# A change to a kernel

A Trainium2 kernel in raw Bass. Each change is traced through the code before it is run; then its result is given, and at the end why.

## The inputs

From the reference program:

~~~python
D_MODEL = 1024
BATCH = 1
SEQ = 256
DEPTH = 2
CHUNK = 64
Q_BLOCK = 128
HEAD_DIM = 64
EPS = 1e-6
NEG_INF = -1e30
A_HEADS = 8
A_KV_HEADS = 2
A_GROUP = A_HEADS // A_KV_HEADS
A_WINDOW = 128
A_WIN_CHUNKS = A_WINDOW // CHUNK
B_HEADS = 8
IDX_HEADS = 8
IDX_DIM = 32
TOPK_MAX = 256
C_HEADS = 8
C_Q_LORA = 384
C_KV_LORA = 256
C_NOPE = 64
C_ROPE = 32
C_V = 64
ROPE_BASE = 10000.0
NUM_BUCKETS = 32
MAX_DISTANCE = 128
N_BRANCH = 3
BRANCH_W = A_HEADS * HEAD_DIM
XA_HEADS = 4
XA_HEAD_DIM = D_MODEL // XA_HEADS
N_MEM = 256
D_FF = 3584
N_EXPERTS = 8
TOP_K_EXPERTS = 2
IN_SPLITS = (A_HEADS * HEAD_DIM, A_KV_HEADS * HEAD_DIM, A_KV_HEADS * HEAD_DIM,
             B_HEADS * HEAD_DIM, HEAD_DIM, HEAD_DIM,
             IDX_HEADS * IDX_DIM, IDX_DIM, IDX_HEADS,
             C_Q_LORA, C_KV_LORA, C_ROPE,
             N_BRANCH * D_MODEL)
IN_COLS = sum(IN_SPLITS)
kernel_name = "chunk_causal_hybrid_gated_mixers_moe"
~~~

The reference program's inputs, by name, type and shape:

~~~text
x: float32 [1, 256, 1024]
mem: float32 [1, 256, 1024]
rel_bias: float32 [32, 16]
norm_mix: float32 [2, 1024]
w_in: float32 [2, 1024, 5448]
sinks: float32 [2, 8]
mla_q_norm: float32 [2, 384]
mla_kv_norm: float32 [2, 256]
mla_w_uq: float32 [2, 384, 768]
mla_w_ukv: float32 [2, 256, 1024]
w_branch: float32 [2, 3, 512, 1024]
w_out: float32 [2, 1024, 1024]
norm_xa: float32 [2, 1024]
norm_mem: float32 [2, 1024]
xa_wq: float32 [2, 1024, 1024]
xa_wkv: float32 [2, 1024, 2048]
xa_wo: float32 [2, 1024, 1024]
norm_ffn: float32 [2, 1024]
ffn_w_gu: float32 [1, 1024, 7168]
ffn_w_down: float32 [1, 3584, 1024]
moe_w_router: float32 [1, 1024, 8]
moe_b_router: float32 [1, 8]
moe_w_gu: float32 [1, 8, 1024, 7168]
moe_w_down: float32 [1, 8, 3584, 1024]
final_norm: float32 [1024]
~~~

## The kernel

This version passes the check below. Parts that the changes do not touch are left out, as marked.

~~~python
from contextlib import ExitStack, contextmanager
import numpy as np
import concourse.bass as bass
from concourse import mybir
F32 = mybir.dt.float32
F32R = mybir.dt.float32r
I32 = mybir.dt.int32
ALU = mybir.AluOpType
ACT = mybir.ActivationFunctionType
AX = mybir.AxisListType
P = 128
S = 256
NT = S // P
D = 1024
# ... lines 15 to 26 left out
F = 3584
E = 8
# ... lines 29 to 35 left out
RAW = 2048
PIECE_SLOTS = 4
PIECE = 1024
UNITS = F // 512 * 6
# ... lines 40 to 45 stand in the diff
    c[:, C_IOTA:C_IOTA + P] = np.arange(P)[None, :]
    c[:, C_TRI:C_TRI + P] = np.arange(P)[:, None] < np.arange(P)[None, :]
    c[:, C_ONES:C_ONES + P] = 1.0
    inv = np.float32(10000.0) ** (-np.arange(0, C_ROPE, 2, dtype=np.float32) / np.float32(C_ROPE))
    ang = np.arange(S, dtype=np.float32)[:, None] * inv[None, :].astype(np.float32)
    for t in range(NT):
# ... lines 52 to 57 stand in the diff
    nf = np.maximum(n, 1).astype(np.float32)
    scaled = np.log(nf / np.float32(exact)) / np.float32(np.log(128 / exact)) * np.float32(half - exact)
    large = np.minimum(exact + scaled.astype(np.int32), half - 1)
    bucket = np.where(rel > 0, half, 0) + np.where(n < exact, n, large)
    onehot = (np.arange(BUCKETS)[:, None] == bucket[None, :]).astype(np.float32)
    return c, onehot
class Tally:
    def __init__(self, nc, ctx, known):
        self.nc, self.ctx, self.known = nc, ctx, known
        self.total, self.steps, self.per_trip = {}, {}, {}
# ... lines 68 to 73 left out
        self.total[s] = 0
        self.names[s] = name
        return s
    def mark(self, sem, *step, by=1):
        self.total[sem] += by
        self.last = (self.names[sem], self.total[sem], self.loop)
        if step:
            self.steps[step] = self.last
        return by
    def same(self, *step):
        self.steps[step] = self.last
# ... lines 85 to 87 left out
    def at(self, *step):
        if self.known is None:
            return 1
        name, value, loop = self.known[0][step]
        if loop is None or loop != self.loop:
            return value
        return (self.pair if name in self.by_pair else self.i) * self.known[1][(loop, name)] + value
    @contextmanager
    def perhaps(self):
        after = dict(self.total)
        yield
        self.total = after
    def previous(self, *step):
        if self.known is None:
            return 1
        name, value, loop = self.known[0][step]
        per_trip = self.known[1][(loop, name)]
        return self.i * per_trip + (value - per_trip)
    def final(self, *step):
        if self.known is None:
            return 1
        name, value, loop = self.known[0][step]
        return value + (self.known[2][loop] - 1) * self.known[1][(loop, name)]
    @contextmanager
    def trips(self, eng, loop, n):
        before = dict(self.total)
# ... lines 114 to 118 left out
        for sem in self.total:
# ... lines 120 to 124 left out
    def pairs(self, eng, loop, n):
        before = dict(self.total)
# ... lines 127 to 132 left out
        for sem in self.total:
# ... lines 134 to 137 left out
class Columns:
    def __init__(self, name, source, rows, col, width, number, unit0, piece0):
        self.name, self.width, self.number = name, width, number
# ... lines 141 to 144 left out
        self.units, self.pieces = [], []
        for k0 in range(0, kt, per_unit):
            ku = min(per_unit, kt - k0)
# ... lines 148 to 154 left out
    blocks, units, pieces, order = {}, [], [], []
    segments = []
    number = 0
    def product(l, name, source, rows, col, cols, step=512):
# ... lines 159 to 193 left out
BLOCKS = [(c, min(WIDE, F - c)) for c in range(0, F, WIDE)]
def mixer_stream(gu, down):
    out = []
    def columns(name, col, width, first):
        ku = RAW // width
        for k in range(0, KD, ku):
            out.append((name, gu, P * k, ku, first + col, width))
    def down_units(col, width):
        for row in range(col, col + width, 256):
            out.append(("D", down, row, 2, 0, D))
    for j, (col, width) in enumerate(BLOCKS):
# ... lines 205 to 210 left out
def trunk(nc, a, out, consts, onehot, known):
    with ExitStack() as ctx:
        tally = Tally(nc, ctx, known)
        mark, same, now, at, previous, final = tally.mark, tally.same, tally.now, tally.at, tally.previous, tally.final
        blocks, units, pieces, order, segments = plan(a)
        room = [nc.sbuf_base if not callable(nc.sbuf_base) else nc.sbuf_base()]
        room[0] = (room[0] + 31) // 32 * 32
        def place(name, shape, dt=F32, offset=None):
            size = int(np.prod(shape[1:])) * 4
            if offset is None:
                offset = room[0]
                room[0] += (size + 31) // 32 * 32
            return nc.alloc_sbuf_tensor_at(name, shape, dt, offset=offset)
# ... lines 224 to 227 left out
        region = room[0]
# ... lines 229 to 232 left out
        biasA_at = room[0]
        biasA = place("biasA", [P, A_H, S])
        biasB = place("biasB", [P, B_H, S])
        cst = place("cst", [P, N_CONST])
# ... lines 237 to 243 left out
        K1 = 1024
# ... lines 245 to 305 left out
        tab = place("tab", [P, 2, E + 2, 4], offset=region + 27 * K1)
        cur = place("cur", [P, 2, 4], offset=region + 27 * K1 + 512)
        gate_back = place("gate_back", [P, 2], offset=region + 27 * K1 + 576)
        rt = place("rt", [P, 12, NT, E], offset=region + 28 * K1)
        r_raw = place("r_raw", [P, KD, E], offset=region + 29 * K1)
        r_hi = place("r_hi", [P, KD, E], F32R, offset=region + 29 * K1 + 256)
        r_lo = place("r_lo", [P, KD, E], F32R, offset=region + 29 * K1 + 512)
# ... lines 313 to 318 stand in the diff
        raw_loaded = [sem(f"raw{i}_loaded") for i in range(RAW_SLOTS)]
        gain_loaded = [sem(f"gain{i}_loaded") for i in range(2)]
        bank_full = [sem(f"bank{b}_full") for b in range(8)]
        act_freed = [sem(f"bank{b}_freed_by_act") for b in range(8)]
        dve_freed = [sem(f"bank{b}_freed_by_dve") for b in range(8)]
        freed = (act_freed, dve_freed)
        bias_stored = sem("bias_stored")
        bias_loaded = sem("bias_loaded")
        choice_ready = sem("choice_ready")
# ... lines 328 to 333 stand in the diff
        tally.by_pair.update(("gather_full", "gather_high", "gather_low", "xg_moved", "xg_moved_low"))
        half_ready = sem("half_ready")
# ... lines 336 to 350 left out
        piece_used = sem("piece_used")
# ... lines 352 to 364 left out
        vector_step = sem("vector_step")
        y_high = sem("y_high")
        x_loaded = [sem(f"x{q}_loaded") for q in range(2)]
        ident_loaded = sem("ident_loaded")
        first_gain_loaded = sem("first_gain_loaded")
        xg_moved = sem("xg_moved")
# ... lines 371 to 387 stand in the diff
        for blk in order:
            for p_, (u, *_) in enumerate(blk.pieces):
                last_piece[u] = blk.piece0 + p_
        for u0, p0, trips in segments:
            for m in range(UNITS * trips):
                last_piece[u0 + m] = p0 + 2 * m + 1
        class Splitter:
            def __init__(self, eng, high):
                self.eng, self.high, self.next = eng, high, 0
            def one(self, p, unit, off, size):
                slot, ps = unit % RAW_SLOTS, p % PIECE_SLOTS
                src = raw[:, slot, off:off + size]
                if self.high:
                    if off == 0:
                        self.eng.wait_ge(raw_loaded[slot], at("raw", unit))
                    if p >= PIECE_SLOTS:
                        self.eng.wait_ge(piece_used, now(piece_used, p - PIECE_SLOTS + 1))
                    self.eng.activation(whi[:, ps, 0:size], src, ACT.Copy).then_inc(high_ready, mark(high_ready, "high", p))
# ... lines 406 to 490 left out
        def fill(pe, b, reader):
            if tally.total[b, "act"]:
                pe.wait_ge(act_freed[b], now(act_freed[b], tally.total[b, "act"]))
            if tally.total[b, "dve"]:
                pe.wait_ge(dve_freed[b], now(dve_freed[b], tally.total[b, "dve"]))
            tally.total[b, reader] += 1
        MIXERS = {
# ... lines 498 to 505 left out
        def dense_pe(pe, turn_rest, turn_next):
# ... lines 507 to 538 left out
            def columns(p, b0, i, half=None):
                piece(p, [(hT_hi[:, 2 * i + c, t * P:(t + 1) * P], hT_lo[:, 2 * i + c, t * P:(t + 1) * P], c, b0 + t,
                               i == 0 and c == 0, i == 3 and c == 1) for c in range(2) for t in range(NT)],
                      half)
# ... lines 543 to 584 left out
            def pieces(p, n):
                for q in range(p, p + n):
                    sp_.one(q, U0 + (q - P0) // 2, PIECE * ((q - P0) % 2), PIECE)
# ... lines 588 to 611 left out
            def pieces(p, n):
                for q in range(p, p + n):
                    sp_.one(q, U0 + (q - P0) // 2, PIECE * ((q - P0) % 2), PIECE)
# ... lines 615 to 653 left out
        def gather_pe(pe, g, which):
# ... lines 655 to 657 left out
            for n_ in (0, 2):
                if which == "next":
                    for b in GATHER[n_:n_ + 2]:
                        j = 3 if b in (0, 2) else 2
                        if b < 2:
                            pe.wait_ge(act_freed[b], at(g, "silu", j, b))
                        else:
                            pe.wait_ge(dve_freed[b], at(g, "act", j, b - 2))
                for q in range(2):
                    b = GATHER[n_ + q]
                    for low in range(2):
                        for t in range(NT):
                            if low:
                                pe.wait_ge(norm_ready, at("h_lo", t))
                            for i in range(2):
                                k = 2 * (n_ + q) + i
                                src = h_lo[:, t] if low else h_hi[t]
# ... lines 675 to 694 stand in the diff
            l, u0, p0, trips, rnd = MIXERS[g]
            for b in GATHER:
                if tally.total[b, "act"]:
# ... lines 698 to 705 stand in the diff
                          stop=True).then_inc(bank_full[4 + nb], mark(bank_full[4 + nb], g, "empty", nb))
            gather_pe(pe, g, "first")
            keep_busy(pe, 6, 12)
            with tally.pairs(pe, g, trips) as (expert, second):
                q = [0]
                def piece(acts, parts, ends):
                    p = p0 + q[0]
                    q[0] += 1
                    pe.wait_ge(high_ready, at("high", p))
# ... lines 715 to 720 left out
                    for c, (k, b, first, last) in enumerate(parts):
                        wl = wlo[:, p % PIECE_SLOTS, 512 * c:512 * c + 512]
                        ins = pe.matmul(bank[b][:, :], hi[:, k, 0:P], wl, start=False, stop=last)
                        if ends and last and c == 0:
                            ins.then_inc(bank_full[4], mark(bank_full[4], g, "out0"))
                    ins.then_inc(piece_used, mark(piece_used, "used", p))
                def columns(name, j, first=0, last=None):
                    b0 = 0 if name == "G" else 2
                    width = BLOCKS[j][1]
                    if first == 0:
                        for c in range(width // 512):
                            fill(pe, b0 + c, "act" if name == "G" else "dve")
                    per = PIECE // width
                    for i in list(range(KD // per))[first:last]:
                        if name == "G" and j == 0 and i % 2 == 0:
                            pe.wait_ge(gather_low, tally.pair * 4 + at(g, "gathered", "first", max(i // 2, 1)))
                        if per == 1:
                            parts = [(i, b0 + c, i == 0, i == KD - 1) for c in range(2)]
                        else:
                            parts = [(per * i + c, b0, per * i + c == 0, per * i + c == KD - 1) for c in range(per)]
                        piece((xg_hi, xg_lo), parts, False)
                    same(g, name, j)
                def down(j, first=0, last=None):
# ... lines 744 to 751 stand in the diff
                        k = parts[0][2] + i
                        ends = j == len(BLOCKS) - 1 and i == n - 1
# ... lines 754 to 762 left out
                for j in range(N):
                    columns("G", j)
                    if j:
# ... lines 766 to 779 stand in the diff
                        with pe.If(second > 0):
                            gather_pe(pe, g, "next")
# ... lines 782 to 785 left out
                same(g, "out1")
                with pe.If(second < 1):
                    pe.wait_ge(xg_moved, at(g, "moved", 0))
# ... lines 789 to 798 stand in the diff
                for n_, b in enumerate(GATHER):
                    act.wait_ge(gather_full, at(g, "gather", which, n_))
                    act.activation(xg_hi[:, 2 * n_:2 * n_ + 2], heads(bank[b][:, :], 2),
                                   ACT.Copy).then_inc(gather_high, mark(gather_high, "hi", g, "gather", which, n_))
            def move_second():
# ... lines 804 to 814 stand in the diff
            with tally.pairs(act, g, trips) as (expert, second):
                q = [0]
                def pieces(n):
                    for _ in range(n):
                        sp_.one(p0 + q[0], u0 + q[0] // 2, PIECE * (q[0] % 2), PIECE)
                        q[0] += 1
                def high_hidden(j):
                    for c, (b, col, k) in enumerate(hid_parts(j)):
                        act.wait_ge(bank_full[b], at(g, "hid", j, c))
                        act.activation(hidTw_hi[:, k:k + 4], heads(bank[b][:, :], 4), ACT.Copy).then_inc(
                            high_copied, mark(high_copied, "hi", g, "hid", j, c))
                def silu(j):
                    act.wait_ge(piece_used, at(g, "G", j))
                    for c in range(BLOCKS[j][1] // 512):
# ... lines 829 to 839 stand in the diff
                pieces(2)
                for j in (1, 2):
# ... lines 842 to 851 left out
                with act.If(second > 0):
                    high_gathered("next")
# ... lines 854 to 860 stand in the diff
                if which == "next":
                    dve.tensor_copy(gate_back[:, :], cur[:, 0, 2:4]).then_inc(expert_step, mark(expert_step, g, "gate back", which))
                    dve.wait_ge(expert_step, at(g, "gate back", which))
                dve.tensor_copy(cur[:, :, :], row).then_inc(expert_step, mark(expert_step, g, "cur", which))
            def find_places(which, t, q):
                if which == "next":
                    dve.wait_ge(expert_step, at(g, "cur", which))
                place_of = cur[:, q, t:t + 1] if which == "next" else tab[:, rnd, q, t:t + 1]
                dve.tensor_scalar(pick[:, t, q * P:(q + 1) * P], cst[:, C_IOTA:C_IOTA + P], place_of, None,
                                  ALU.is_equal).then_inc(expert_step, mark(expert_step, g, "pick", which))
            def low_gathered(which):
                for n_, b in enumerate(GATHER):
# ... lines 873 to 891 stand in the diff
                for q in range(2):
                    find_places("first", t, q)
            meanwhile()
            find_row("first", tab[:, rnd, 0:2, :])
            low_gathered("first")
            with tally.pairs(dve, g, trips) as (e, second):
                q = [0]
                def pieces(n):
                    for _ in range(n):
                        sp_.one(p0 + q[0], u0 + q[0] // 2, PIECE * (q[0] % 2), PIECE)
                        q[0] += 1
                def low_hidden(j):
                    for c, (b, col, k) in enumerate(hid_parts(j)):
                        dve.wait_ge(high_copied, at("hi", g, "hid", j, c))
                        dve.tensor_tensor(hidTw_lo[:, k:k + 4], heads(bank[b][:, :], 4), hidTw_hi[:, k:k + 4].bitcast(F32),
                                          ALU.subtract).then_inc(dve_freed[b], mark(dve_freed[b], "lo", g, "hid", j, c))
                def act_times_up(j):
                    dve.wait_ge(piece_used, at(g, "U", j))
                    for c in range(BLOCKS[j][1] // 512):
                        cs = slice(512 * c, 512 * c + 512)
# ... lines 912 to 924 stand in the diff
                find_row("next", tab[:, rnd, bass.ds(e + 1, 2), :])
                for t in range(NT):
# ... lines 927 to 947 left out
                    low_gathered("next")
                with dve.If(second < 1):
# ... lines 950 to 958 stand in the diff
        def route(dve):
            dve.wait_ge(bank_full[7], at("logits_turned"))
            dve.wait_ge(router_loaded, at("r_b"))
            for t in range(NT):
                dve.scalar_tensor_tensor(rt[:, 0, t], bank[7][:, t * E:(t + 1) * E], rstd(1, "ffn", t), r_bias[:, :],
                                         ALU.mult, ALU.add).then_inc(*((dve_freed[7], mark(dve_freed[7], "logits")) if t else
                                                                       (vector_step, mark(vector_step))))
            dve.wait_ge(dve_freed[7], at("logits"))
            def step(ins):
                ins.then_inc(vector_step, mark(vector_step))
                dve.wait_ge(vector_step, tally.total[vector_step])
            for t in range(NT):
                dve.max(rt[:, 8, t], rt[:, 0, t]).then_inc(vector_step, mark(vector_step))
            dve.wait_ge(vector_step, tally.total[vector_step])
            dve.tensor_scalar(rs[:, 4:6].unsqueeze(2), rt[:, 8, :, 0:1], -1.0, None, ALU.mult).then_inc(
                top_ready, mark(top_ready, "top"))
            step(dve.memset(rt[:, 8, :, 2:8], -TAKEN))
            for t in range(NT):
                dve.match_replace(rt[:, 1, t], rt[:, 8, t], rt[:, 0, t], TAKEN).then_inc(vector_step, mark(vector_step))
            dve.wait_ge(vector_step, tally.total[vector_step])
            dve.tensor_scalar(rt[:, 5], rt[:, 1], 0.5 * TAKEN, None, ALU.is_lt).then_inc(choice_ready, mark(choice_ready, "chosen"))
            dve.wait_ge(choice_ready, at("chosen"))
# ... lines 981 to 984 left out
            step(dve.reciprocal(rs[:, 8:10], rs[:, 6:8]))
            gates_of = rs[:, 8:10].unsqueeze(2).to_broadcast([P, NT, E])
            for rnd in range(2):
                dve.tensor_tensor(tab[:, rnd, 0:E, 2:4].rearrange("p e t -> p t e"), rt[:, 7], gates_of, ALU.mult).then_inc(
                    vector_step, mark(vector_step))
# ... lines 990 to 997 stand in the diff
                                     ALU.subtract).then_inc(norm_ready, mark(norm_ready, "h_lo", t))
        def route_again(dve):
# ... lines 1000 to 1007 stand in the diff
            sp.dma_start(gain_row[:, :], a["norm_mix"][0:1, :]).then_inc(
                first_gain_loaded, mark(first_gain_loaded, 0, "mix", "gain row", by=16))
            n = 0
            def straight(l):
                nonlocal n
                while units[n] is not None:
                    src, k0, ku, col, width = units[n]
                    view = src.rearrange("(k p) n -> p k n", p=P)[:, k0:k0 + ku, col:col + width]
                    load_unit(sp, n, view, ku * width)
                    n += 1
                    if n == 1:
                        sp.wait_ge(x_loaded[0], at("x_in", 0))
                        sp.dma_start(cst[:, C_IDENT + P:], consts[:, C_IDENT + P:]).then_inc(
                            consts_loaded, mark(consts_loaded, "consts", by=16))
            def dense_gu(j, n, base=None, m0=0, halves=(0, 1, 0, 1), sides=(0, 0, 1, 1)):
                view = a["ffn_w_gu"].rearrange("e (k p) n -> p (e k) n", p=P)
                for m in range(4):
                    src = view[:, 4 * halves[m]:4 * halves[m] + 4, bass.ds(512 * j + F * sides[m], 512)]
                    load_unit(sp, n + m, src, RAW, base, None if base is None else m0 + m)
            def dense_down(k, n, base=None, m0=0):
                view = a["ffn_w_down"].rearrange("e (k p) n -> p (e k) n", p=P)
                for m in range(2):
                    load_unit(sp, n + m, view[:, bass.ds(k + 2 * m, 2), :], RAW, base, None if base is None else m0 + m)
            def expert_trip(g, expert):
# ... lines 1032 to 1039 stand in the diff
                dense_gu(i + 1, U0 + 4, P0 + 8, 0)
                dense_down(4 * i, U0 + 8, P0 + 8, 4)
            for c in range(2):
                load_unit(sp, U0 + UNITS - 2 + c, a["ffn_w_down"].rearrange("e (k p) n -> p (e k) n", p=P)
# ... lines 1044 to 1048 left out
            def store_out(g):
                for t in range(NT):
                    sp.wait_ge(y_normed, at(g, "fin", "y", t))
                    sp.dma_start(out.rearrange("b (t p) d -> p (b t) d", p=P)[:, t:t + 1, :], y_out[:, t:t + 1, :]).then_inc(
                        out_stored, mark(out_stored, g, "out_stored", t, by=16))
            sp.wait_ge(more_known, at("more"))
            again = sp.value_load(more[0:1, 0:1], min_val=0, max_val=1)
            store_out("experts")
            with tally.perhaps(), sp.If(again > 0):
                sp.wait_ge(out_stored, at("experts", "out_stored", 1))
# ... lines 1059 to 1065 left out
        def _(pool):
# ... lines 1067 to 1129 left out
            for l in range(DEPTH):
# ... lines 1131 to 1154 left out
                if l:
                    pool.wait_ge(bank_full[7], at(l, "X", "S", 1, 7))
                    pool.dma_start(r_raw[:, :, :], a["moe_w_router"][0].rearrange("(k p) e -> p k e", p=P)).then_inc(
                        router_loaded, mark(router_loaded, "r_w", by=16))
                    pool.dma_start(r_bias[:, :], a["moe_b_router"][0].partition_broadcast(P)).then_inc(
                        router_loaded, mark(router_loaded, "r_b", by=16))
                for t in range(NT):
                    normalise(l, "X", t, X_H, smX[:, t])
# ... lines 1163 to 1178 stand in the diff
        def _(act):
            sp_ = Splitter(act, True)
            def square(key, src, dst, col):
                act.activation(dst, src, ACT.Square, accum_out=stats[:, col:col + 1]).then_inc(
                    squares_ready, mark(squares_ready, *key))
# ... lines 1184 to 1193 left out
            def transposed_high(key, hi, kt0, t, b, kts=4):
                act.wait_ge(bank_full[b], at(*key))
                act.activation(hi[:, kt0:kt0 + kts, t * P:(t + 1) * P], heads(bank[b][:, 0:kts * P], kts), ACT.Copy).then_inc(
# ... lines 1197 to 1270 left out
            for l in range(DEPTH):
# ... lines 1272 to 1439 left out
                if l:
                    def high_of_h(t):
                        act.activation(h_hi[t][:, :], h[:, t, :], ACT.Copy, scale=rstd(l, "ffn", t)).then_inc(
# ... lines 1443 to 1446 left out
                    act.activation(logits_T[:, :], bank[0][0:E, 0:S], ACT.Copy).then_inc(
# ... lines 1448 to 1450 left out
                    for t in range(NT):
                        act.activation(rt[:, 6, t], rt[:, 0, t], ACT.Exp, bias=rs[:, 4 + t:5 + t]).then_inc(
                            exp_ready, mark(exp_ready, "rexp", t))
                    act.activation(stats[:, 94:95], stats[:, 95:96], ACT.Silu).then_inc(exp_ready, mark(exp_ready, "silu's table"))
                    mixer_act(act, sp_, "experts")
                else:
                    dense_act(act, sp_)
                sp_.next = segments[l][1] + PIECES * segments[l][2]
# ... lines 1459 to 1466 stand in the diff
            act.wait_ge(more_known, at("more"))
            again = act.value_load(more[0:1, 0:1], min_val=0, max_val=1)
            final_squares("experts")
            with tally.perhaps(), act.If(again > 0):
                mixer_act(act, sp_, "experts2")
# ... lines 1472 to 1846 left out
        def _(dve):
            sp_ = Splitter(dve, False)
            def norm_ms(l, name):
                c0, n = cols(l, name)
                key = (l, name)
# ... lines 1852 to 1863 left out
            def norm(l, name, src, dst, g):
                norm_ms(l, name)
                key = (l, name)
# ... lines 1867 to 1896 left out
            def scaled_scores(l, m, t, heads_of, buf, bias, scale):
                nk = NK[t]
                j0 = S - nk
                for b, hs in heads_of:
                    dve.wait_ge(bank_full[b], at(l, m, "S", t, b))
                    step = hs[1] - hs[0]
# ... lines 1903 to 1907 left out
                    src = heads(bank[b][:, 0:n * nk], n)
                    if bias is None:
                        ins = dve.tensor_scalar(dst, src, scale, None, ALU.mult)
                    else:
                        bv = bias[:, :, j0:S].rearrange("p (g two) k -> p two g k", two=2)[:, hs[0] % 2, hs[0] // 2:hs[0] // 2 + n]
                        ins = dve.scalar_tensor_tensor(dst, src, scale, bv, ALU.mult, ALU.add)
# ... lines 1914 to 1981 left out
            def add_to_x(l, name, b, t):
# ... lines 1983 to 1985 left out
                if name == "WO":
                    ins = dve.scalar_tensor_tensor(x[:, t, cs], bank[bk][:, 0:512], 0.5, x[:, t, cs], ALU.mult, ALU.add)
                else:
                    ins = dve.tensor_tensor(x[:, t, cs], bank[bk][:, 0:512], x[:, t, cs], ALU.add)
                ins.then_inc(dve_freed[bk], mark(dve_freed[bk], "merge", l, name, b, t))
            def index_scores(l, t):
                nk = NK[t]
                sc = score[:, t, 0:nk]
                for n_, hh in enumerate([r + 4 * g for r in range(4) for g in range(2)]):
# ... lines 1995 to 1997 left out
                    src = bank[4 + r][:, g * nk:(g + 1) * nk]
# ... lines 1999 to 2001 left out
                    else:
                        ins = dve.scalar_tensor_tensor(sc, src, w_, sc, ALU.mult, ALU.add)
# ... lines 2004 to 2306 left out
def build(fresh, shapes):
    known = None
    for _ in range(2):
        nc = fresh()
        a = {n: nc.dram_tensor(f"in_{n}", shapes[n], F32, kind="ExternalInput").ap() for n in _INS}
        consts = nc.dram_tensor("in_consts", [P, N_CONST], F32, kind="ExternalInput").ap()
        onehot = nc.dram_tensor("in_onehot", [BUCKETS, 384], F32, kind="ExternalInput").ap()
        out = nc.dram_tensor("out", [1, S, D], F32, kind="ExternalOutput").ap()
        tally = trunk(nc, a, out, consts, onehot, known)
# ... lines 2316 to 2325 left out
~~~

## The check

Each version is built for the chip and then run in the instruction-level simulator with its race detector on. The run must end, and the outputs must be finite and agree with the reference within bounds. A version can fail by a data race, a semaphore race, a deadlock, NaN or inf, wrong values, a read of memory that it has not written, or a refusal by the build. The simulator fills memory that was never written with NaN and refuses most reads of bytes that still belong to an earlier tile.

## Change 1, to the kernel above

~~~diff
--- before.py
+++ after.py
@@ -40,6 +40,8 @@
 PIECES = 2 * UNITS
 C_IDENT, C_IOTA, C_TRI, C_ONES = 0, 128, 256, 384
 C_COS, C_SIN, C_FLIP, N_CONST = 512, 544, 576, 704
+C_ROWS = N_CONST
+N_CONST += E
 def constants():
     c = np.zeros((P, N_CONST), np.float32)
     c[:, C_IDENT:C_IDENT + P] = np.eye(P)
@@ -52,6 +54,7 @@
         c[:, C_COS + 16 * t:C_COS + 16 * t + 16] = np.cos(ang[t * P:(t + 1) * P])
         c[:, C_SIN + 16 * t:C_SIN + 16 * t + 16] = np.sin(ang[t * P:(t + 1) * P])
     c[:, C_FLIP:C_FLIP + P] = np.eye(P)[::-1]
+    c[:, C_ROWS:C_ROWS + E] = P * (np.arange(E)[None, :] + 1)
     rel = np.arange(384) - 255
     half, exact = BUCKETS // 2, BUCKETS // 4
     n = np.abs(rel)
@@ -313,6 +316,12 @@
         r_bias = place("r_bias", [P, E], offset=region + 29 * K1 + 768)
         logits_T = place("logits_T", [E, S], offset=region + 35 * K1)
         rs = place("rs", [P, 16], offset=region + 30 * K1)
+        y_sb = place("y_sb", [P, D], offset=region + 19 * K1)
+        rows = place("rows", [P, NT, 2, D], offset=biasA_at)
+        chosen = place("chosen", [P, 3, NT, 2 * E], offset=region + 30 * K1 + 192)
+        terms = place("terms", [P, 4, NT, E], offset=region + 30 * K1 + 576)
+        row_gate = place("row_gate", [P, 2, NT], offset=region + 30 * K1 + 832)
+        row_at = nc.alloc_sbuf_tensor_at("row_at", [P, 2, NT], mybir.dt.uint32, offset=region + 30 * K1 + 864)
         more = nc.alloc_sbuf_tensor_at("more", [P, 1], I32, offset=region + 30 * K1 + 128)
         assert room[0] <= (nc.sbuf_usable_end if not callable(nc.sbuf_usable_end) else nc.sbuf_usable_end()), room
         sem = tally.semaphore
@@ -328,6 +337,9 @@
         consts_loaded = sem("consts_loaded")
         exp_ready = sem("exp_ready")
         expert_step = sem("expert_step")
+        rows_stored = sem("rows_stored")
+        rows_gathered = sem("rows_gathered")
+        row_step = sem("row_step")
         gather_full = sem("gather_full")
         gather_high = sem("gather_high")
         gather_low = sem("gather_low")
@@ -371,17 +383,20 @@
         xg_moved_low = sem("xg_moved_low")
         y_normed = sem("y_normed")
         bias_dram = nc.dram_tensor("bias_by_difference", [16, 384], F32, kind="Internal")
+        y_rows = nc.dram_tensor("expert_rows", [E * P, D], F32, kind="Internal")
         bank = [ctx.enter_context(nc.psum_tensor(f"bank{b}", [P, 512], F32)) for b in range(8)]
         ident = cst[:, C_IDENT:C_IDENT + P]
         def heads(ap, n):
             return ap.rearrange("p (h k) -> p h k", h=n)
-        def load_unit(sp, n, src, size, l_base=None, m=None):
+        def load_unit(sp, n, src, size, l_base=None, m=None, stored=None):
             slot = n % RAW_SLOTS
             if n >= RAW_SLOTS:
                 if m is None:
                     sp.wait_ge(low_ready, last_piece[n - RAW_SLOTS] + 1)
                 else:
                     sp.wait_ge(low_ready, now(low_ready, l_base + 2 * (m - RAW_SLOTS) + 2))
+            if stored is not None:
+                sp.wait_ge(rows_stored, stored)
             sp.dma_start(raw[:, slot, 0:size].rearrange("p (k n) -> p k n", k=src.shape[1]), src).then_inc(
                 raw_loaded[slot], mark(raw_loaded[slot], "raw", n, by=16))
         last_piece = {}
@@ -675,20 +690,14 @@
                                 ins = pe.matmul(bank[b][:, i * 2 * P:(i + 1) * 2 * P], src[:, k * P:(k + 1) * P], pick[:, t, :],
                                                 start=not low and t == 0 and i == 0, stop=bool(low) and t == NT - 1 and i == 1)
                     ins.then_inc(gather_full, mark(gather_full, g, "gather", which, n_ + q))
-        def back_pe(pe, g, which, t):
-            pe.wait_ge(dve_freed[4], at(g, "y", 0, which))
-            pe.wait_ge(dve_freed[5], at(g, "y", 1, which))
-            for nb in range(2):
-                back_product(pe, g, which, t, nb)
-        def back_product(pe, g, which, t, nb):
-            b = back_bank(which, t, nb)
+        def back_product(pe, g, t, nb):
+            b = back_bank(t, nb)
             fill(pe, b, "dve")
             pe.matmul(bank[b][:, :], scatter[:, t], y_hi[:, 512 * nb:512 * nb + 512], start=True, stop=False)
             pe.matmul(bank[b][:, :], scatter[:, t], y_lo[:, 512 * nb:512 * nb + 512], start=False,
-                      stop=True).then_inc(bank_full[b], mark(bank_full[b], g, "back", which, t, nb))
-        BACK = ((6, 7), (6, 7))
-        def back_bank(which, t, nb):
-            return 2 + nb if which == "last" and t else BACK[t][nb]
+                      stop=True).then_inc(bank_full[b], mark(bank_full[b], g, "back", t, nb))
+        def back_bank(t, nb):
+            return 2 + nb if t else 6 + nb
         def hid_parts(j):
             return [(6 + c, 512 * c, 8 * (j == len(BLOCKS) - 1) + 4 * c) for c in range(BLOCKS[j][1] // 512)]
         def mixer_pe(pe, g):
@@ -698,8 +707,8 @@
                     pe.wait_ge(act_freed[b], now(act_freed[b], tally.total[b, "act"]))
                 if tally.total[b, "dve"]:
                     pe.wait_ge(dve_freed[b], now(dve_freed[b], tally.total[b, "dve"]))
-            fill(pe, 4, "dve")
-            fill(pe, 5, "dve")
+            fill(pe, 4, "act")
+            fill(pe, 5, "act")
             pe.wait_ge(expert_step, at(g, "nothing"))
             for nb in range(2):
                 pe.matmul(bank[4 + nb][:, :], scatter[:, 0], hT_hi[:, 0:2, :], start=True,
@@ -744,8 +753,8 @@
                     parts = hid_parts(j)
                     n = 4 * len(parts)
                     if j == 0 and first == 0:
-                        fill(pe, 4, "dve")
-                        fill(pe, 5, "dve")
+                        fill(pe, 4, "act")
+                        fill(pe, 5, "act")
                     for i in list(range(n))[first:last]:
                         if i % 4 == 0:
                             pe.wait_ge(dve_freed[parts[i // 4][0]], at("lo", g, "hid", j, i // 4))
@@ -766,14 +775,11 @@
                         turn_hidden(j - 1)
                         columns("U", j)
                     else:
-                        back_pe(pe, g, "previous", 0)
                         fill(pe, 5, "act")
                         for t in range(NT):
                             ins = pe.transpose(bank[5][:, t * P:(t + 1) * P], pick[:, t, 0:P].bitcast(F32), ident)
                         ins.then_inc(bank_full[5], mark(bank_full[5], g, "scatter"))
-                        columns("U", j, last=4)
-                        back_pe(pe, g, "previous", 1)
-                        columns("U", j, first=4)
+                        columns("U", j)
                     if j == N - 1:
                         down(j - 1, last=2)
                         turn_hidden(j)
@@ -789,10 +795,13 @@
                     pe.wait_ge(xg_moved_low, at(g, "moved", 1))
                 pe.wait_ge(act_freed[5], at(g, "scatter_out"))
             keep_busy(pe, 0, 9)
+            for nb in range(2):
+                tally.total[4 + nb, "act"] -= 1
+                tally.total[4 + nb, "dve"] += 1
             for t in range(NT):
                 for nb in range(2):
-                    pe.wait_ge(dve_freed[4 + nb], at(g, "y", nb, "last"))
-                    back_product(pe, g, "last", t, nb)
+                    pe.wait_ge(dve_freed[4 + nb], at(g, "y", nb))
+                    back_product(pe, g, t, nb)
         def mixer_act(act, sp_, g):
             l, u0, p0, trips, rnd = MIXERS[g]
             def high_gathered(which):
@@ -804,11 +813,16 @@
                 act.wait_ge(piece_used, at(g, "U", 3))
                 act.activation(xg_hi[:, :, 0:P], xg_hi[:, :, P:2 * P].bitcast(F32), ACT.Copy).then_inc(
                     xg_moved, mark(xg_moved, g, "moved", 0))
-            def take_y(which, full):
+            def take_y(out0, out1):
                 for nb in range(2):
-                    act.wait_ge(full[nb][0], full[nb][1])
+                    act.wait_ge((bank_full[4], piece_used)[nb], (out0, out1)[nb])
+                    act.activation(y_sb[:, 512 * nb:512 * nb + 512], bank[4 + nb][:, :], ACT.Copy).then_inc(
+                        act_freed[4 + nb], mark(act_freed[4 + nb], g, "y out", nb))
+            def last_y(out0, out1):
+                for nb in range(2):
+                    act.wait_ge((bank_full[4], piece_used)[nb], (out0, out1)[nb])
                     act.activation(y_hi[:, 512 * nb:512 * nb + 512], bank[4 + nb][:, :], ACT.Copy).then_inc(
-                        y_high, mark(y_high, g, "y high", nb, which))
+                        y_high, mark(y_high, g, "y high", nb))
             high_gathered("first")
             act.wait_ge(bank_full[4], at(g, "empty", 0))
             act.wait_ge(bank_full[5], at(g, "empty", 1))
@@ -829,11 +843,10 @@
                         act.activation(hidw[:, j % 2, 512 * c:512 * c + 512], bank[c][:, :],
                                        ACT.Silu).then_inc(act_freed[c], mark(act_freed[c], g, "silu", j, c))
                 pieces(3)
-                take_y("previous", [(bank_full[4], previous(g, "out0")), (piece_used, previous(g, "out1"))])
+                take_y(previous(g, "out0"), previous(g, "out1"))
                 pieces(9)
                 silu(0)
                 pieces(2)
-                act.wait_ge(bank_full[BACK[1][1]], at(g, "back", "previous", 1, 1))
                 act.wait_ge(bank_full[5], at(g, "scatter"))
                 act.activation(scatter[:, :, :], heads(bank[5][:, 0:2 * P], 2),
                                ACT.Copy).then_inc(act_freed[5], mark(act_freed[5], g, "scatter_out"))
@@ -854,7 +867,7 @@
                 with act.If(second < 1):
                     move_second()
                 pieces(7)
-            take_y("last", [(bank_full[4], final(g, "out0")), (piece_used, final(g, "out1"))])
+            last_y(final(g, "out0"), final(g, "out1"))
         def mixer_dve(dve, sp_, g, meanwhile=lambda: None):
             l, u0, p0, trips, rnd = MIXERS[g]
             def find_row(which, row):
@@ -873,19 +886,29 @@
                     dve.wait_ge(gather_high, at("hi", g, "gather", which, n_))
                     dve.tensor_tensor(xg_lo[:, 2 * n_:2 * n_ + 2], heads(bank[b][:, :], 2), xg_hi[:, 2 * n_:2 * n_ + 2].bitcast(F32),
                                       ALU.subtract).then_inc(gather_low, mark(gather_low, g, "gathered", which, n_))
-            def take_y(which):
+            def last_y():
                 for nb in range(2):
-                    dve.wait_ge(y_high, at(g, "y high", nb, which))
+                    dve.wait_ge(y_high, at(g, "y high", nb))
                     cs = slice(512 * nb, 512 * nb + 512)
                     dve.tensor_tensor(y_lo[:, cs], bank[4 + nb][:, :], y_hi[:, cs].bitcast(F32), ALU.subtract).then_inc(
-                        dve_freed[4 + nb], mark(dve_freed[4 + nb], g, "y", nb, which))
-            def add_back(which, t):
+                        dve_freed[4 + nb], mark(dve_freed[4 + nb], g, "y", nb))
+            def add_rows():
+                dve.wait_ge(row_step, at(g, "row places"))
+                for i in range(2):
+                    for t in range(NT):
+                        dve.wait_ge(rows_gathered, at(g, "rows", i, t))
+                        if i:
+                            dve.wait_ge(vector_step, at(g, "row added", 0, t))
+                        dve.scalar_tensor_tensor(x[:, t, :], rows[:, t, i, :], row_gate[:, i, t:t + 1], x[:, t, :], ALU.mult,
+                                                 ALU.add).then_inc(vector_step, mark(vector_step, g, "row added", i, t))
+            def add_back(t):
+                dve.wait_ge(vector_step, at(g, "row added", 1, t))
                 for nb in range(2):
-                    b = back_bank(which, t, nb)
-                    dve.wait_ge(bank_full[b], at(g, "back", which, t, nb))
+                    b = back_bank(t, nb)
+                    dve.wait_ge(bank_full[b], at(g, "back", t, nb))
                     cs = slice(512 * nb, 512 * nb + 512)
                     dve.scalar_tensor_tensor(x[:, t, cs], bank[b][:, :], gate_back[:, t:t + 1], x[:, t, cs], ALU.mult,
-                                             ALU.add).then_inc(dve_freed[b], mark(dve_freed[b], g, "added", which, t, nb))
+                                             ALU.add).then_inc(dve_freed[b], mark(dve_freed[b], g, "added", t, nb))
             if g == "experts2":
                 nothing_yet(dve, g)
             for t in range(NT):
@@ -912,13 +935,7 @@
                         dve.wait_ge(act_freed[c], at(g, "silu", j, c))
                         dve.tensor_tensor(hidw[:, j % 2, cs], hidw[:, j % 2, cs], bank[2 + c][:, :], ALU.mult).then_inc(
                             dve_freed[2 + c], mark(dve_freed[2 + c], g, "act", j, c))
-                pieces(3)
-                take_y("previous")
-                pieces(7)
-                add_back("previous", 0)
-                pieces(4)
-                add_back("previous", 1)
-                pieces(6)
+                pieces(20)
                 act_times_up(0)
                 pieces(1)
                 dve.wait_ge(bank_full[5], at(g, "scatter"))
@@ -950,9 +967,10 @@
                     dve.tensor_copy(xg_lo[:, :, 0:P], xg_lo[:, :, P:2 * P].bitcast(F32)).then_inc(
                         xg_moved_low, mark(xg_moved_low, g, "moved", 1))
                 pieces(7)
-            take_y("last")
+            add_rows()
+            last_y()
             for t in range(NT):
-                add_back("last", t)
+                add_back(t)
         def nothing_yet(dve, g):
             dve.memset(gate_back[:, :], 0.0).then_inc(expert_step, mark(expert_step, g, "gate back", "first"))
             dve.memset(scatter[:, :, :].bitcast(F32), 0.0).then_inc(expert_step, mark(expert_step, g, "nothing"))
@@ -990,8 +1008,9 @@
             dve.memset(tab[:, :, E:, :], 4096.0).then_inc(vector_step, mark(vector_step))
             nothing_yet(dve, "experts")
             dve.wait_ge(bank_full[6], at("places"))
-            step(dve.tensor_tensor(tab[:, 0, 0:E, 0:2].rearrange("p e t -> p t e"), bank[6][:, 0:16].rearrange("p (t e) -> p t e", t=NT),
-                                   rt[:, 9], ALU.add))
+            dve.tensor_tensor(tab[:, 0, 0:E, 0:2].rearrange("p e t -> p t e"), bank[6][:, 0:16].rearrange("p (t e) -> p t e", t=NT),
+                              rt[:, 9], ALU.add).then_inc(vector_step, mark(vector_step, "table", 0))
+            dve.wait_ge(vector_step, at("table", 0))
         def split_h(dve, t):
             dve.wait_ge(high_copied, at("h_hi", t))
             dve.scalar_tensor_tensor(h_lo[:, t, :], h[:, t, :], rstd(1, "ffn", t), h_hi[t][:, :].bitcast(F32), ALU.mult,
@@ -1000,8 +1019,8 @@
             dve.tensor_reduce(rs[:, 10:11], bank[6][:, 16:24], AX.X, ALU.max).then_inc(dve_freed[6], mark(dve_freed[6], "ranks"))
             dve.wait_ge(dve_freed[6], at("ranks"))
             dve.tensor_scalar(more[:, :], rs[:, 10:11], P + 0.5, None, ALU.is_gt).then_inc(more_known, mark(more_known, "more"))
-            dve.tensor_scalar(tab[:, 1, 0:E, 0:2], tab[:, 0, 0:E, 0:2], -float(P), None, ALU.add).then_inc(vector_step, mark(vector_step))
-            dve.wait_ge(vector_step, tally.total[vector_step])
+            dve.tensor_scalar(tab[:, 1, 0:E, 0:2], tab[:, 0, 0:E, 0:2], -float(P), None, ALU.add).then_inc(vector_step, mark(vector_step, "table", 1))
+            dve.wait_ge(vector_step, at("table", 1))
         block = ctx.enter_context(nc.Block())
         @block.sync
         def _(sp):
@@ -1032,8 +1051,15 @@
                 l, u0, p0, trips, rnd = MIXERS[g]
                 stream = mixer_stream(a["moe_w_gu"][0], a["moe_w_down"][0])
                 for m, (_, src, row, ku, col, width) in enumerate(stream):
+                    if m == 9:
+                        block = y_rows.ap().rearrange("(e p) d -> p e d", p=P)[:, bass.ds(expert, 1), :]
+                        left, right = at(g, "y out", 0), at(g, "y out", 1)
+                        sp.wait_ge(act_freed[4], left)
+                        sp.wait_ge(act_freed[5], right)
+                        sp.dma_start(block, y_sb[:, :].unsqueeze(1)).then_inc(rows_stored, mark(rows_stored, g, "row block", by=16))
                     view = src[bass.ds(expert, 1)].rearrange("e (k p) n -> p (e k) n", p=P)[:, row // P:row // P + ku, col:col + width]
-                    load_unit(sp, u0 + m, view, ku * width, p0, m)
+                    stored = at(g, "row block") if m == 15 else None
+                    load_unit(sp, u0 + m, view, ku * width, p0, m, stored)
             straight(0)
             dense_gu(0, U0, halves=(0, 0, 1, 1), sides=(0, 1, 0, 1))
             with tally.trips(sp, "dense", J - 1) as i:
@@ -1163,16 +1189,59 @@
                 power((l, "ffn"), cols(l, "ffn"))
             pool.wait_ge(norm_ready, at(1, "ffn", "h", 1, 1))
             load_gain(0, ("fin", "gain"), a["final_norm"])
+            def find_rows(g):
+                rnd = MIXERS[g][4]
+                def step(ins, *key):
+                    ins.then_inc(row_step, mark(row_step, *key))
+                    pool.wait_ge(row_step, tally.total[row_step])
+                pool.wait_ge(vector_step, at("table", rnd))
+                pool.wait_ge(consts_loaded, at("consts"))
+                place_of = tab[:, rnd, 0:E - 1, 0:2].rearrange("p e t -> p t e")
+                gate_of = tab[:, rnd, 0:E - 1, 2:4].rearrange("p e t -> p t e")
+                some = slice(0, E - 1)
+                inside, count, first = (chosen[:, i, :, E:2 * E - 1] for i in range(3))
+                def before(i, d):
+                    return chosen[:, i, :, E - d:2 * E - 1 - d]
+                step(pool.memset(chosen[:, :, :, :], 0.0))
+                step(pool.memset(terms[:, :, :, :], 0.0))
+                step(pool.tensor_scalar(inside, place_of, -0.5, None, ALU.is_gt))
+                step(pool.tensor_scalar(count, place_of, P - 0.5, None, ALU.is_lt))
+                step(pool.tensor_tensor(inside, inside, count, ALU.mult))
+                step(pool.tensor_tensor(count, inside, before(0, 1), ALU.add))
+                step(pool.tensor_tensor(first, count, before(1, 2), ALU.add))
+                step(pool.tensor_tensor(count, first, before(2, 4), ALU.add))
+                step(pool.tensor_scalar(first, count, -1.0, 2.0, ALU.mult, ALU.add))
+                step(pool.tensor_tensor(first, first, inside, ALU.mult))
+                step(pool.tensor_tensor(count, inside, first, ALU.subtract))
+                step(pool.tensor_tensor(terms[:, 0, :, some], place_of, cst[:, C_ROWS:C_ROWS + E - 1].unsqueeze(1).to_broadcast([P, NT, E - 1]),
+                                        ALU.add))
+                step(pool.tensor_tensor(terms[:, 1, :, some], terms[:, 0, :, some], count, ALU.mult))
+                step(pool.tensor_tensor(terms[:, 0, :, some], terms[:, 0, :, some], first, ALU.mult))
+                step(pool.tensor_tensor(terms[:, 2, :, some], gate_of, first, ALU.mult))
+                step(pool.tensor_tensor(terms[:, 3, :, some], gate_of, count, ALU.mult))
+                for n_ in (4, 2, 1):
+                    step(pool.tensor_tensor(terms[:, :, :, 0:n_], terms[:, :, :, 0:n_], terms[:, :, :, n_:2 * n_], ALU.add))
+                step(pool.tensor_copy(row_at[:, :, :], terms[:, 0:2, :, 0]))
+                step(pool.tensor_copy(row_gate[:, :, :], terms[:, 2:4, :, 0]))
+                same(g, "row places")
+                pool.wait_ge(rows_stored, final(g, "row block"))
+                for i in range(2):
+                    for t in range(NT):
+                        pool.indirect_dma_start(rows[:, t, i, :], None, y_rows.ap(),
+                                                bass.IndirectOffsetOnAxis(ap=row_at[:, i, t:t + 1], axis=0)).then_inc(
+                                                    rows_gathered, mark(rows_gathered, g, "rows", i, t, by=16))
             def final_power(g):
                 c = FIN_COLS[g]
                 for t in range(NT):
                     pool.wait_ge(mean_ready, at(g, "fin", "ms", t))
                     pool.tensor_tensor(stats[:, c + 4 + t:c + 5 + t], stats[:, c + 2 + t:c + 3 + t], stats[:, 95:96],
                                        ALU.pow).then_inc(rstd_ready, mark(rstd_ready, g, "fin", "rstd", t))
+            find_rows("experts")
             pool.wait_ge(more_known, at("more"))
             again = pool.value_load(more[0:1, 0:1], min_val=0, max_val=1)
             final_power("experts")
             with tally.perhaps(), pool.If(again > 0):
+                find_rows("experts2")
                 final_power("experts2")
             pool.drain()
         @block.scalar
@@ -1459,8 +1528,8 @@
             def final_squares(g):
                 for t in range(NT):
                     for nb in range(2):
-                        b = back_bank("last", t, nb)
-                        act.wait_ge(dve_freed[b], at(g, "added", "last", t, nb))
+                        b = back_bank(t, nb)
+                        act.wait_ge(dve_freed[b], at(g, "added", t, nb))
                         cs = slice(512 * nb, 512 * nb + 512)
                         act.activation(y_junk[:, t, cs], x[:, t, cs], ACT.Square, accum_out=half_sq(0, nb, t)).then_inc(
                             squares_ready, mark(squares_ready, g, "fin", "ssq", nb, t))
~~~

### Trace

1. Hunks in order.
- Constants: `C_ROWS` (eight columns holding 128..1024); `N_CONST` 704 to 712.
- Placement: `y_sb` (4 KiB at region+19K), `rows` (16 KiB at `biasA_at`), `chosen`, `terms`, `row_gate`, `row_at` inside region+30K.
- Semaphores: `rows_stored`, `rows_gathered`, `row_step`.
- DRAM: `y_rows` [1024, 1024]; `load_unit` gains `stored`.
- PE: per-trip `back_pe` removed; banks 4 and 5 freed by ACT, by DVE only at the end.
- ACT: `take_y` copies the banks to `y_sb`; `last_y` keeps the high part; the wait on `BACK[1][1]` goes.
- DVE: per-trip `take_y` and `add_back` go; `add_rows` added.
- Route: "table" marks on `vector_step`.
- SP: a block store at m == 9, a wait at m == 15.
- Pool: `find_rows` and four indirect gathers. ACT `final_squares` renamed keys.

2. Space. `chosen` is 3·2·16·4 = 384 bytes, from 192 to 576. `terms` is 256, to 832. `row_gate` is 16, to 848; `row_at` is 864 to 880. `rs` ends at 64 and `more` stands at 128, so none of these meet. `rows` is 2·2·1024·4 = 16384, exactly `biasA` plus `biasB` (8192 each). Growth of `cst` is 32 bytes. What else lies at region+19K or is aliased onto `biasA_at` is left out.

3. Is the row numbering right? In trip e, `take_y` reads the output that `previous(g, "out0")` names, so it copies expert e-1, and SP stores to block `bass.ds(expert, 1)`. Trip 0 stores the "empty" product, which has a zero `scatter` as an operand; trip 1 stores expert 0 in block 1; trip 7 stores expert 6 in block 7. `C_ROWS` gives 128·(e+1), so expert 0 place 5 becomes row 133, in block 1. Expert 7 goes through `scatter` and `gate_back`, both of which now belong to the last expert when the loop ends. A token without a chosen row gets row 0, which was stored, with gate 0.

4. The prefix count. `inside` occupies columns 8..14 and columns 0..7 are zeroed. Windows of 2, 4 and 8 give an inclusive count. With two chosen experts the count is 1, then 2, so `first` = (2 - count)·inside is 1, then 0, and `count` becomes the second flag. The third slot is reused only after its reader because every Pool step waits on `row_step`. The tree over 4, 2, 1 includes index 7, which the memset zeroed. Operands are SBUF, so GpSimd's PSUM prohibition is not touched.

5. Is `y_sb` overwritten while its store reads it? SP waits `act_freed[4]` and `act_freed[5]`, issues the store with 16 on `rows_stored`, and before unit 15 waits `at(g, "row block")`. ACT waits `raw_loaded` for unit 15 before splitting it, in the same trip. Its next `take_y` is therefore after the store landed. The same wait keeps two stores from being in flight together on `rows_stored`: values 16, 32, ... 128 are met one at a time.

6. Can SP stall? At m == 9 it needs "y out", which ACT issues after only `pieces(3)` (units 0 and 1) and the previous trip's PE output. Those units were requested before m == 9. No cycle appears.

7. Bank counts. Relative to the start, bank 4 gets one empty fill and then one per trip; ACT frees one per trip. For eight trips that is 9 fills and 8 ACT frees, and the last fill is freed by DVE. `tally.total[4 + nb, "act"] -= 1` and `"dve"] += 1` balance it. Bank 5 has the scatter fill as well: its first trip waits for "y out", and its down fill waits for `scatter_out`. The totals agree, 17 fills and 16 ACT frees.

8. Removed wait on `BACK[1][1]`: it protected `scatter` from being overwritten during a back product. The only remaining readers are the empty product, covered by ACT's two "empty" waits, and the final products after the loop. That removal closes.

9. DVE `x` updates. Pass 1 for t waits `"row added", 0, t`; `add_back(t)` waits `"row added", 1, t`. `row_gate` is covered by `at(g, "row places")`, which `same` ties to the last `row_step` increment.

10. The gathers. Pool waits `final(g, "row block")` = 128, so all eight blocks have landed. It then issues four `indirect_dma_start` calls in a row, each with `.then_inc(rows_gathered, mark(rows_gathered, g, "rows", i, t, by=16))`. No wait stands between them. The recorded values are 16 for (0,0), 32 for (0,1), 48 for (1,0), 64 for (1,1).

11. What does DVE's wait for 16 prove? `dve.wait_ge(rows_gathered, at(g, "rows", i, t))` is at 16 first, and DVE then reads `rows[:, 0, 0, :]`. The four transfers may all be in flight. The Trainium skill, "DMA: Bandwidth & Descriptors", says that each engine posts its own increments and that two DMAs in flight sharing one semaphore can let a wait pass before the first has landed. It asks for one semaphore per in-flight slot. So some increments of (0,1) can complete the 16 while a share of (0,0) is missing.

12. Does anything else order it? Issuing all four from Pool puts them on one queue, but the same skill page says the 16 engines are not ordered against each other. DVE's other conditions are `row_step`, satisfied before the gathers are issued, and its own `vector_step`. Neither sees a gather land. Only 64 is a sound total; 16, 32 and 48 are ambiguous. Elsewhere the kernel separates some such loads: `x_loaded` has one semaphore per q, `raw_loaded` one per slot, and `ident_loaded` and `first_gain_loaded` stand apart.

13. Second round. `rows`, `row_gate` and `y_rows` are reused by "experts2". Pool's `final_power("experts")` waits on the means, and ACT's `final_squares("experts")` on the additions, so reuse follows the earlier reads. That part closes.

14. Forecast: the arithmetic, bank accounting and `y_sb` reuse hold up. The fault found is in step 11: three intermediate waits on `rows_gathered` that increments of different in-flight gathers can meet. A detector that follows semaphores should report it at DVE's first such wait, before the outputs matter. The remaining doubts are the omitted aliases and whether the detector treats one Pool queue as ordered.

Verdict before the run: it fails with a semaphore race (chance of passing: 32 in 100).

### Result

The version failed with a semaphore race.

~~~text
SemaphoreRace: DVE (I-13988) waits for semaphore $139 rows_gathered >= 16, which can be met by Pool (I-1439) (incremented it to 16) and also by Pool (I-1448) (incremented it to 64): on hardware the wait may pass after either.
~~~

## Trying a fix

Step 11 found it: DVE's `rows_gathered >= 16` wait belongs to gather (0,0), recorded at 16, while Pool's I-1448, raising the count to 64, is gather (1,1). The fix gives each in-flight gather its own semaphore, which also keeps the per-row waits.

~~~diff
--- before.py
+++ after.py
@@ -339,5 +339,5 @@
         expert_step = sem("expert_step")
         rows_stored = sem("rows_stored")
-        rows_gathered = sem("rows_gathered")
+        rows_gathered = [sem(f"rows{q}_gathered") for q in range(4)]
         row_step = sem("row_step")
         gather_full = sem("gather_full")
@@ -897,5 +897,5 @@
                 for i in range(2):
                     for t in range(NT):
-                        dve.wait_ge(rows_gathered, at(g, "rows", i, t))
+                        dve.wait_ge(rows_gathered[2 * i + t], at(g, "rows", i, t))
                         if i:
                             dve.wait_ge(vector_step, at(g, "row added", 0, t))
@@ -1230,5 +1230,5 @@
                         pool.indirect_dma_start(rows[:, t, i, :], None, y_rows.ap(),
                                                 bass.IndirectOffsetOnAxis(ap=row_at[:, i, t:t + 1], axis=0)).then_inc(
-                                                    rows_gathered, mark(rows_gathered, g, "rows", i, t, by=16))
+                                                    rows_gathered[2 * i + t], mark(rows_gathered[2 * i + t], g, "rows", i, t, by=16))
             def final_power(g):
                 c = FIN_COLS[g]
~~~

Each wait now counts 16 from one gather only. The second round raises the same semaphore to 32, after Pool's wait on the means, which likely follows DVE's additions and so the first-round waits. Three more semaphores are taken, likely within the 256 on the core, of which some are reserved. The remaining risk is a fault that the race hid, mainly in the aliases of `rows` or `y_sb`; it weighs less than the closed fault. Chance of passing: 80 in 100.

The patched version passed the check.

The run confirms that no other fault stops the check, though the patched version was not run on a chip. The patch cures the fault: each of the four gathers has its own semaphore, so each wait for 16 counts one transfer. It keeps the gathers in flight together and DVE's separate waits, and costs three more semaphores. The order of the second round that the try gives rests partly on left-out lines, as its "likely" says.

## Why change 1 failed

The rule is on the Trainium skill's page "DMA: Bandwidth & Descriptors": with two DMAs in flight on one semaphore, a wait can pass before the earlier has landed, seen on trn2. Before the change no gather DMA delivered the rows added to `x`; `add_back` read a PSUM bank after its `bank_full` wait. A chip could add stale bytes of `rows` to `x`; the failing version was not run on one.

The trace in hindsight. The forecast was right, and steps 10 to 12 decided it. Step 3 says that `scatter` and `gate_back` "now belong to the last expert when the loop ends"; the printed `find_row` copies `cur[:, 0, 2:4]` into `gate_back` before loading the next row, which supports that for `gate_back`, but the lines around its call are partly left out. Step 2 left the aliases at region+19K and `biasA_at` open for the same reason. The result settles the doubt about one Pool queue for this wait, since the detector did not treat the increments of these gathers as ordered. The patched version, which the repair alone separates from the failing one, leaves no check failure from the aliases.

To carry over. When several DMAs are issued without waits between them on one semaphore, check that each consumer waits for the full total of those in flight, or that each has its own semaphore; an intermediate multiple of 16 identifies none of them.
